# Dilated-group keys repacked as high and low side by side, with the score matmuls and mask/min step of `unit_b` rewritten to match

A Trainium2 kernel in Tile, reviewed for correctness before it was run.

## The reference

~~~python
import jax, jax.numpy as jnp
from jax import lax
import numpy as np
D_MODEL = 1024
BATCH = 1
SEQ = 512
DEPTH = 1
HEAD_DIM = 64
ROT_DIM = HEAD_DIM // 4
ROPE_THETA = 500000.0
BLOCK = 128
A_Q_HEADS = 16
A_KV_HEADS = 4
A_WINDOW = 128
B_GROUPS = ((128, 1), (512, 4), (2048, 16))
B_NG = len(B_GROUPS)
B_HEADS_PER_GROUP = 4
B_HEADS = B_NG * B_HEADS_PER_GROUP
A_Q_W = A_Q_HEADS * HEAD_DIM
A_KV_W = A_KV_HEADS * HEAD_DIM
B_W = B_HEADS * HEAD_DIM
SPLITS = (A_Q_W, A_Q_W + A_KV_W, A_Q_W + 2 * A_KV_W, A_Q_W + 2 * A_KV_W + B_W, A_Q_W + 2 * A_KV_W + 2 * B_W)
IN_W = A_Q_W + 2 * A_KV_W + 3 * B_W
A_OUT_W = A_Q_W
B_OUT_W = B_HEADS_PER_GROUP * HEAD_DIM
N_BRANCH = 2
D_FF = ((8 * D_MODEL // 3 + 255) // 256) * 256
DN_ALPHA = (2 * DEPTH) ** 0.25
DN_BETA = (8 * DEPTH) ** -0.25
LN_EPS = 1e-5
NEG = -1e30
kernel_name = "hybrid_gated_window_dilated_encoder_layer"
def layer_norm(x, g, b):
    xf = x.astype(jnp.float32)
    mu = xf.mean(-1, keepdims=True)
    var = jnp.square(xf - mu).mean(-1, keepdims=True)
    return ((xf - mu) * lax.rsqrt(var + LN_EPS) * g.astype(jnp.float32) + b.astype(jnp.float32)).astype(x.dtype)
def rope_partial(t, pos):
    half = ROT_DIM // 2
    inv = ROPE_THETA ** (-jnp.arange(half, dtype=jnp.float32) / half)
    ang = pos.astype(jnp.float32)[:, None] * inv[None, :]
    cos = jnp.cos(ang)[None, :, None, :].astype(t.dtype)
    sin = jnp.sin(ang)[None, :, None, :].astype(t.dtype)
    t1, t2, tp = t[..., :half], t[..., half:ROT_DIM], t[..., ROT_DIM:]
    return jnp.concatenate([t1 * cos - t2 * sin, t1 * sin + t2 * cos, tp], axis=-1)
def windowed_gqa_sink(q, k, v, sink):
    b, s, hq, dh = q.shape
    hkv = k.shape[2]
    g = hq // hkv
    nb = s // BLOCK
    pad = ((0, 0), (BLOCK, BLOCK), (0, 0), (0, 0))
    kp = jnp.pad(k, pad)
    vp = jnp.pad(v, pad)
    qg = q.reshape(b, s, hkv, g, dh)
    sk = sink.astype(jnp.float32).reshape(1, hkv, g, 1)
    scale = dh ** -0.5
    def block(i):
        start = i * BLOCK
        qb = lax.dynamic_slice_in_dim(qg, start, BLOCK, axis=1)
        kb = lax.dynamic_slice_in_dim(kp, start, 3 * BLOCK, axis=1)
        vb = lax.dynamic_slice_in_dim(vp, start, 3 * BLOCK, axis=1)
        qpos = start + jnp.arange(BLOCK)
        kpos = start - BLOCK + jnp.arange(3 * BLOCK)
        valid = (jnp.abs(kpos[None, :] - qpos[:, None]) <= A_WINDOW) & ((kpos >= 0) & (kpos < s))[None, :]
        sc = jnp.einsum('bqkgd,bskd->bkgqs', qb, kb).astype(jnp.float32) * scale
        sc = jnp.where(valid, sc, NEG)
        m = jnp.maximum(sc.max(-1), sk)
        p = jnp.exp(sc - m[..., None])
        den = p.sum(-1) + jnp.exp(sk - m)
        o = jnp.einsum('bkgqs,bskd->bqkgd', p, vb.astype(jnp.float32))
        o = o / den.transpose(0, 3, 1, 2)[..., None]
        return o.reshape(b, BLOCK, hq * dh)
    out = lax.map(block, jnp.arange(nb))
    return out.transpose(1, 0, 2, 3).reshape(b, s, hq * dh)
def dilated_mixture(q, k, v):
    b, s, ng, hg, dh = q.shape
    nb = s // BLOCK
    scale = dh ** -0.5
    qs = [q[:, :, gi] for gi in range(ng)]
    ks = [k[:, :, gi] for gi in range(ng)]
    vs = [v[:, :, gi] for gi in range(ng)]
    def block(i):
        start = i * BLOCK
        qpos = start + jnp.arange(BLOCK)
        outs, maxs, dens = [], [], []
        for gi, (w, d) in enumerate(B_GROUPS):
            n_side = (w // 2) // d
            offs = jnp.arange(-n_side, n_side + 1) * d
            idx = qpos[:, None] + offs[None, :]
            valid = (idx >= 0) & (idx < s)
            idx_c = jnp.clip(idx, 0, s - 1)
            qb = lax.dynamic_slice_in_dim(qs[gi], start, BLOCK, axis=1)
            kb = jnp.take(ks[gi], idx_c, axis=1)
            vb = jnp.take(vs[gi], idx_c, axis=1)
            sc = jnp.einsum('bqhd,bqjhd->bhqj', qb, kb).astype(jnp.float32) * scale
            sc = jnp.where(valid[None, None], sc, NEG)
            m = sc.max(-1)
            p = jnp.exp(sc - m[..., None])
            l = p.sum(-1)
            o = jnp.einsum('bhqj,bqjhd->bqhd', p, vb.astype(jnp.float32)) / l.transpose(0, 2, 1)[..., None]
            outs.append(o)
            maxs.append(m)
            dens.append(l)
        m_all = jnp.stack(maxs)
        l_all = jnp.stack(dens)
        wts = l_all * jnp.exp(m_all - m_all.max(0, keepdims=True))
        wts = wts / wts.sum(0, keepdims=True)
        o = (wts.transpose(0, 1, 3, 2)[..., None] * jnp.stack(outs)).sum(0)
        return o.reshape(b, BLOCK, hg * dh)
    out = lax.map(block, jnp.arange(nb))
    return out.transpose(1, 0, 2, 3).reshape(b, s, hg * dh)
def setup_inputs(seed: int = 0) -> dict:
    key = jax.random.key(seed)
    ks = jax.random.split(key, 16)
    f32 = jnp.float32
    n = lambda k, shape, sc: jax.random.normal(k, shape, f32) * sc
    x = jax.random.normal(ks[0], (BATCH, SEQ, D_MODEL), f32)
    w_in = n(ks[1], (DEPTH, D_MODEL, IN_W), D_MODEL ** -0.5)
    col_scale = np.ones((IN_W,), np.float32)
    col_scale[SPLITS[1]:SPLITS[2]] = DN_BETA
    col_scale[SPLITS[4]:] = DN_BETA
    w_in = w_in * jnp.asarray(col_scale)
    a_sink = n(ks[2], (DEPTH, A_Q_HEADS), 0.5)
    w_gate = n(ks[3], (DEPTH, D_MODEL, N_BRANCH * D_MODEL), D_MODEL ** -0.5)
    b_gate = n(ks[4], (DEPTH, N_BRANCH * D_MODEL), 0.1)
    w_br_a = n(ks[5], (DEPTH, A_OUT_W, D_MODEL), A_OUT_W ** -0.5)
    w_br_b = n(ks[6], (DEPTH, B_OUT_W, D_MODEL), B_OUT_W ** -0.5)
    w_out = n(ks[7], (DEPTH, D_MODEL, D_MODEL), DN_BETA * D_MODEL ** -0.5)
    ln1_g = 1.0 + n(ks[8], (DEPTH, D_MODEL), 0.02)
    ln1_b = n(ks[9], (DEPTH, D_MODEL), 0.02)
    w_ff_gate = n(ks[10], (DEPTH, D_MODEL, D_FF), D_MODEL ** -0.5)
    w_ff_up = n(ks[11], (DEPTH, D_MODEL, D_FF), D_MODEL ** -0.5)
    w_ff_down = n(ks[12], (DEPTH, D_FF, D_MODEL), DN_BETA * D_FF ** -0.5)
    ln2_g = 1.0 + n(ks[13], (DEPTH, D_MODEL), 0.02)
    ln2_b = n(ks[14], (DEPTH, D_MODEL), 0.02)
    return {"x": x, "w_in": w_in, "a_sink": a_sink, "w_gate": w_gate, "b_gate": b_gate,
            "w_br_a": w_br_a, "w_br_b": w_br_b, "w_out": w_out, "ln1_g": ln1_g, "ln1_b": ln1_b,
            "w_ff_gate": w_ff_gate, "w_ff_up": w_ff_up, "w_ff_down": w_ff_down,
            "ln2_g": ln2_g, "ln2_b": ln2_b}
def reference(x, w_in, a_sink, w_gate, b_gate, w_br_a, w_br_b, w_out, ln1_g, ln1_b,
              w_ff_gate, w_ff_up, w_ff_down, ln2_g, ln2_b):
    b, s, _ = x.shape
    pos = jnp.arange(s)
    h = x
    for l in range(DEPTH):
        proj = h @ w_in[l]
        qa, ka, va, qb, kb, vb = jnp.split(proj, SPLITS, axis=-1)
        qa = rope_partial(qa.reshape(b, s, A_Q_HEADS, HEAD_DIM), pos)
        ka = rope_partial(ka.reshape(b, s, A_KV_HEADS, HEAD_DIM), pos)
        va = va.reshape(b, s, A_KV_HEADS, HEAD_DIM)
        qb = rope_partial(qb.reshape(b, s, B_HEADS, HEAD_DIM), pos).reshape(b, s, B_NG, B_HEADS_PER_GROUP, HEAD_DIM)
        kb = rope_partial(kb.reshape(b, s, B_HEADS, HEAD_DIM), pos).reshape(b, s, B_NG, B_HEADS_PER_GROUP, HEAD_DIM)
        vb = vb.reshape(b, s, B_NG, B_HEADS_PER_GROUP, HEAD_DIM)
        o_a = windowed_gqa_sink(qa, ka, va, a_sink[l]).astype(h.dtype)
        o_b = dilated_mixture(qb, kb, vb).astype(h.dtype)
        gates = jax.nn.sigmoid(h @ w_gate[l] + b_gate[l])
        g_a, g_b = jnp.split(gates, N_BRANCH, axis=-1)
        mixed = g_a * (o_a @ w_br_a[l]) + g_b * (o_b @ w_br_b[l])
        y = mixed @ w_out[l]
        h = layer_norm(DN_ALPHA * h + y, ln1_g[l], ln1_b[l])
        f = (jax.nn.silu(h @ w_ff_gate[l]) * (h @ w_ff_up[l])) @ w_ff_down[l]
        h = layer_norm(DN_ALPHA * h + f, ln2_g[l], ln2_b[l])
    return h
_drawn_inputs = setup_inputs
def setup_inputs(seed=0):
    import zlib
    import numpy as np
    out = dict(_drawn_inputs(seed))
    spreads = {}
    factors = {'a_sink': 28.054,
     'w_gate': 5.626,
     'b_gate': 33.163,
     'w_br_a': 2.975,
     'w_br_b': 3.147,
     'ln1_g': 2.879,
     'ln1_b': 2.736,
     'ln2_g': 7.546,
     'ln2_b': 7.888}
    for name, (base, spread) in spreads.items():
        noise = np.random.default_rng([zlib.crc32(name.encode()), seed]).standard_normal(out[name].shape)
        drawn = base * np.exp(spread * noise) if base else spread * noise
        out[name] = __import__('jax').numpy.asarray(drawn.astype(out[name].dtype))
    for name, factor in factors.items():
        out[name] = (out[name] * factor).astype(out[name].dtype)
    return out
~~~

## The kernel before

This version passed the check below.

Parts that the change does not touch are left out, as marked.

~~~python
import heapq
from collections import deque
from contextlib import ExitStack
import concourse.bass as bass
import concourse.tile as tile
from concourse import mybir
from concourse._compat import with_exitstack
F32 = mybir.dt.float32
F32R = mybir.dt.float32r
BF16 = mybir.dt.bfloat16
AF = mybir.ActivationFunctionType
ALU = mybir.AluOpType
P = 128
S = 512
D = 1024
KD = D // P
DFF = 2816
NFF = DFF // P
NR = 4
ALPHA = 2.0 ** 0.25
LN_EPS = 1e-5
BIG = 3.0e38
U_KA = 0
U_QA = U_KA + 2
U_VA = U_QA + 8
U_QKB = U_VA + 2
U_V0 = U_QKB + 12
U_VB = U_V0 + 2
U_GATE = U_VB + 4
U_BRA = U_GATE + 16
U_BRB = U_BRA + 8
U_OUT = U_BRB + 2
U_FF = U_OUT + 8
U_DOWN = U_FF + 2 * NFF
N_UNITS = U_DOWN + NFF
PE, ACT, DVE, POOL, SP = "PE", "ACT", "DVE", "POOL", "SP"
HOP, HOP_PE, SAME = 0.20, 0.33, 0.11
BIAS = 0.2
SPARE, SPARE2 = 18, 8
BRANCHES = "a0 a1 a2 b0 a3 b1 b2 a4 b3 b4 a5 b5 b6 a6 b7 a7"
N_BEGIN = 2
N_HALF = 3
N_LAST1, N_LAST = 5, 4
BANKS = dict(dense=3, s=2, tb=2, o=1, d=8)
UNITS = 2
SPIN = 4
CUTS = ((0, 128), (128, 256), (256, 512))
FIRST = {("k", 0): (-1000, -998.2, -997.2), ("q", 0): (-998.8, -998.1, -997.1), ("v", 0): (-998.7, -998, -997),
# ... lines 49 to 52 left out
STEPS = {6 * c + f: [(c, n) for n in ns] for c in range(3)
         for f, ns in ((6, (0, 1)), (7, (2,)), (8, (3,)), (9, (4,)), (10, (5,)), (11, (6,))) if 6 * c + f < 22}
STEPS[21] = [(2, 4), (2, 5), (2, 6)]
ORDER = """
# ... lines 57 to 70 left out
class Program:
# ... lines 72 to 137 left out
    def run(self):
# ... lines 139 to 143 left out
        dma = [0.0, 0.0]
        def add(o):
            heapq.heappush(times, o.ready)
            for e, _ in o.alts:
# ... lines 148 to 233 left out
    def stuck(self, pending):
        raise RuntimeError("no operation can go on: " + str(self.used) + str(
            {e: [(o.prio, [b.keys for b in o.bufs if b.tile is None]) for o in v[:6]]
             for e, v in pending.items()}))
def act(n, psum=False, extra=0):
    return (0.052 if psum else 0.094) + 0.000833 * n + 0.093 * extra
def dve(n, fast=False, extra=0.0):
    return 0.069 + (0.00074 if fast else 0.00104) * n + extra
def pe(n):
    return max(0.11, 0.0133 + n / 2400)
@with_exitstack
def hybrid_layer(ctx: ExitStack, tc: tile.TileContext, wpack, xT, xtok, sink, bgate,
# ... lines 246 to 248 left out
    slab = ctx.enter_context(tc.tile_pool(name="slab", bufs=1))
    dram = ctx.enter_context(tc.tile_pool(name="dram", bufs=1, space=bass.MemoryType.DRAM))
    psum = ctx.enter_context(tc.tile_pool(name="psum", bufs=8, space=bass.MemoryType.PSUM))
    N_SLOT = 85 - 2 * N_TWO
# ... lines 253 to 261 left out
    def slot(dt=F32, cls=None):
        cls = cls or "gen"
        return Buf("slot", cls, lambda: slab.tile([P, S], dt, tag="slab", bufs=N_SLOT, name=name("sl")))
    def bank(cls):
        return Buf("bank", cls, lambda: psum.tile([P, S], F32, tag="bank", bufs=8, name=name("ps")))
    def two(dt=F32R):
        return Buf("two", None, lambda: slab.tile([P, 2, S], dt, tag="two", bufs=N_TWO, name=name("tw")))
    def x4():
        return Buf("x4", None, lambda: slab.tile([P, 4, S], F32R, tag="x4", bufs=4, name=name("x4")))
    def stats():
        return Buf("st", None, lambda: slab.tile([P, 96], F32, tag="st", bufs=4, name=name("st")))
    def fixed(shape, nm):
        b = Buf("fixed", None, None)
        b.tile = slab.tile(shape, F32, tag=nm, bufs=1, name=nm)
        return b
    def copy(eng, dst, src):
        if eng == ACT:
            nc.scalar.activation(dst, src, AF.Copy)
# ... lines 280 to 295 left out
    LOOK, LOOK_E, LOOK_W, LOOK_U, LOOK_T = 130.0, 80.0, 30.0, 15.0, (-300.0, -118.0, -114.5, -108.0)
# ... lines 297 to 331 left out
    warm = slab.tile([P, S], BF16, tag="warm", bufs=1, name="warm")
    warmb = Buf("fixed", None, None)
    warmb.tile = warm
    op([(DVE, 0.3)], lambda e: nc.vector.memset(warm, 0.0), writes=[warmb], abs_prio=-2000)
    wps = bank("tb")
    def spin(e):
        for i in range(2):
            mm(wps.t, warm[:, :P], warm, start=True, stop=True)
    for i in range(SPIN):
        op([(PE, 0.86)], spin, reads=[warmb], writes=[wps], abs_prio=-2000 + i)
    xh4, xl4 = [x4(), x4()], [x4(), x4()]
    xh = [lambda k=k: xh4[k // 4].t[:, k % 4] for k in range(KD)]
# ... lines 344 to 350 left out
    for j in range(KD):
        st, ap = slot(F32, "xs"), FIRST["x"][j]
        load(st, xT[j], abs_prio=ap)
        th, tl = xtok_of(j)
        op(cp_alts(S), lambda e, j=j, st=st: copy(e, xh[j](), st.t), reads=[st], writes=[th], abs_prio=ap)
        op([(DVE, dve(S))], lambda e, j=j, st=st: nc.vector.tensor_tensor(
            xl[j](), st.t, f32(xh[j]()), op=ALU.subtract), reads=[st, th], writes=[tl], abs_prio=ap)
    cosT, sinT, mA, mB = slot(), slot(), slot(), slot()
    for t_, src, ap in ((cosT, ropec, -119.5), (sinT, ropes, -119.4)):
        for i in range(8):
            op([(POOL, 1.0)], lambda e, t_=t_, i=i, src=src: nc.gpsimd.dma_start(t_.t[16 * i:16 * i + 16], src[0:16]),
               writes=[(t_, i)], abs_prio=ap, moves=0.1)
    load(mA, maska, abs_prio=-119.3, dst=lambda: mA.t[:, :384])
# ... lines 364 to 369 left out
    def feat_k(ps, wu, k, mov, toks, nk=KD, col=None, n0=0, n1=S):
        j, c = col(k) if col else (k // 4, (k % 4) * P)
        wh, wl = wu[j]
        mh, ml = mov[0][k], mov[1][k]
        def go(e):
            a, b = wh.t[:, c:c + P], wl.t[:, c:c + P]
            x0, x1 = mh()[:, n0:n1], ml()[:, n0:n1]
            o = ps.t[:, n0:n1]
            mm(o, a, x0, start=(k == 0), stop=False)
            mm(o, a, x1, start=False, stop=False)
            mm(o, b, x0, start=False, stop=(k == nk - 1))
        op([(PE, 3 * pe(n1 - n0))], go, reads=[wtok(wh, c), wtok(wl, c), *toks(k)], writes=[ps])
        pr.T += 3 * pe(n1 - n0)
    XM = (xh, xl)
    def feat_x(ps, wu):
        for k in range(KD):
            feat_k(ps, wu, k, XM, xtok_of)
    EV, NOW = -100.0, -300.0
    SHUF = [*range(8, 16), *range(0, 8), *range(24, 32), *range(16, 24)]
    class Turn:
        def __init__(self):
            self.m, self.t = [], slot()
        def add(self, ps, post, *args):
            raw, n = slot(), len(self.m)
            op(cp_alts(S, True), lambda e: copy(e, raw.t, ps.t), reads=[ps], writes=[raw], prio=EV)
            for hh in range(2):
                op([(SP, 0.1)], lambda e, a=64 * hh, d=32 * n + 16 * hh: nc.sync.dma_start(
                    self.t.t[d:d + 16], raw.t[a:a + 16]), reads=[raw], writes=[(self.t, n, hh)], prio=EV)
            heads = [tuple(slot(F32R) for _ in range(1 + (post is k_post))) for _ in range(2)]
            self.m.append((raw, heads, post, args))
            return [post.head(h, hh, *args) for hh, h in enumerate(heads)]
        def turn(self):
            n = len(self.m)
            t, w = self.t, slot()
            r = slice(0, 32 * n)
            toks = [(t, i, hh) for i in range(n) for hh in range(2)]
            op([(DVE, dve(S, extra=0.03))], lambda e: nc.vector.stream_shuffle(w.t[r], t.t[r], SHUF), reads=toks,
               writes=[w], prio=EV)
            op([(DVE, dve(S))], lambda e: nc.vector.tensor_tensor(t.t[r], t.t[r], cosT.t[r], op=ALU.mult),
               reads=[*toks, *[(cosT, i) for i in range(8)]], writes=[t], prio=EV)
            op([(DVE, dve(S))], lambda e: nc.vector.tensor_tensor(w.t[r], w.t[r], sinT.t[r], op=ALU.mult),
               reads=[w, *[(sinT, i) for i in range(8)]], writes=[w], prio=EV)
            op([(DVE, dve(S))], lambda e: nc.vector.tensor_tensor(t.t[r], t.t[r], w.t[r], op=ALU.add),
               reads=[t, w], writes=[t], prio=EV)
            for i, (raw, heads, post, args) in enumerate(self.m):
                for hh in range(2):
                    op([(SP, 0.1)], lambda e, raw=raw, a=64 * hh, d=32 * i + 16 * hh: nc.sync.dma_start(
                        raw.t[a:a + 16], t.t[d:d + 16]), reads=[t, raw], writes=[(raw, hh)], prio=EV)
                post(raw, heads, *args)
    def view(ap, nt, src):
        if nt == 0:
            return ap
        if src:
            return ap.rearrange("p (r t i) -> p t r i", r=4, t=nt)
        return ap.rearrange("p (t r i) -> p t r i", r=4, t=nt)
    def q_post(R, heads, nt, kv_half):
        for hh in range(2):
            a = 64 * hh
            hr = 64 * kv_half[hh]
            lr = 64 - hr
            t, = heads[hh]
            op(cp64(), lambda e, t=t, a=a, hr=hr: copy(
                e, view(t.t[hr:hr + 64], nt, False), view(R.t[a:a + 64], nt, True)),
               reads=[R, (R, hh)], writes=[(t, "h"), (t, "room")], prio=EV)
            op([(DVE, dve(S, extra=0.11))], lambda e, t=t, a=a, hr=hr, lr=lr: nc.vector.tensor_tensor(
                view(t.t[lr:lr + 64], nt, False), view(R.t[a:a + 64], nt, True),
                view(f32(t.t[hr:hr + 64]), nt, False), op=ALU.subtract),
               reads=[R, (R, hh), (t, "h")], writes=[(t, "l")], prio=EV)
    q_post.head = lambda h, hh, nt, kv_half: (h[0], 64 * kv_half[hh])
    def k_post(R, heads, nt):
        for hh in range(2):
            a, c = 64 * hh, 64 - 64 * hh
            t, kl = heads[hh]
            for d, key in ((a, "h"), (c, "d")):
                op(cp64(), lambda e, t=t, a=a, d=d: copy(
                    e, view(t.t[d:d + 64], nt, False), view(R.t[a:a + 64], nt, True)),
                   reads=[R, (R, hh)], writes=[(t, key), (kl, "room" + key)], prio=EV)
            op([(DVE, dve(S, extra=0.11))], lambda e, t=t, kl=kl, a=a: nc.vector.tensor_tensor(
                view(kl.t[a:a + 64], nt, False), view(R.t[a:a + 64], nt, True),
                view(f32(t.t[a:a + 64]), nt, False), op=ALU.subtract),
               reads=[R, (R, hh), (t, "h")], writes=[(kl, "h")], prio=EV)
            op(cp64(), lambda e, kl=kl, a=a, c=c: copy(e, kl.t[c:c + 64], f32(kl.t[a:a + 64])),
               reads=[(kl, "h")], writes=[(kl, "d")], prio=EV)
    k_post.head = lambda h, hh, nt: h
    def scores(o_of, q, qc, k, kc, n):
        (qt, hr), (kt, kl) = q, k
        def go():
            o = o_of()
            mm(o, qt.t[:, qc:qc + P], kt.t[:, kc:kc + n], start=True, stop=False, skip_group_check=True)
            mm(o, qt.t[:, qc:qc + P], kl.t[:, kc:kc + n], start=False, stop=True, skip_group_check=True)
        return go, [(qt, "h"), (qt, "l"), (kt, "h"), (kt, "d"), (kl, "h"), (kl, "d")]
    def turned_values(u, nt, turn_by=0, done=None):
        src = []
        w = S // nt
        for i in range(2):
            ps = done
            if i or not done:
                ps = bank("dense")
                feat_x(ps, unit(u + i))
            t = slot()
            def evac(e, t=t, ps=ps):
                s = view(ps.t, nt, True)
                if turn_by:
                    copy(e, view(t.t[:, turn_by * w:], nt - turn_by, False), s[:, :nt - turn_by])
                    copy(e, view(t.t[:, :turn_by * w], turn_by, False), s[:, nt - turn_by:])
                else:
                    copy(e, view(t.t, nt, False), s)
            op(cp_alts(S, True), evac, reads=[ps], writes=[t], prio=EV)
            src.append(t)
        res = []
        for b in range(NR):
            pb = bank("tb")
            def turn(e, pb=pb, b=b):
                for i in range(2):
                    nc.tensor.transpose(pb.t[:, i * P:(i + 1) * P], src[i].t[:, b * P:(b + 1) * P], ident.t)
            op([(PE, 0.22)], turn, reads=[*src, ident], writes=[pb])
            res.append(value_split(pb))
        return res
    def value_split(pb, c0=0):
        t = slot(F32R)
        v = lambda: t.t.rearrange("p (h c) -> p h c", h=4)
        s = lambda: pb.t[:, c0:c0 + 256].rearrange("p (h c) -> p h c", h=4)
        op(cp_alts(256, True), lambda e: copy(e, v()[:, :, 0:64], s()), reads=[pb],
           writes=[(t, "h"), (t, "room")], prio=EV)
        op([(DVE, dve(256))], lambda e: nc.vector.tensor_tensor(
            v()[:, :, 64:128], s(), f32(v()[:, :, 0:64]), op=ALU.subtract),
           reads=[pb, (t, "h")], writes=[(t, "l")], prio=EV)
        return t
    def vtok(t):
        return [(t, "h"), (t, "l")]
    def token_values():
        parts_ = []
        for k in range(KD):
# ... lines 503 to 506 left out
            split(st, h, l, prio=-LOOK, hold=[(l, "room")])
            parts_.append((h, l))
        res = ([], [])
        for r in range(NR):
            ps = bank("dense")
            for k in range(KD):
                wh, wl = parts_[k]
                def go(e, ps=ps, k=k, wh=wh, wl=wl, r=r):
                    a, b = xh[k]()[:, r * P:(r + 1) * P], xl[k]()[:, r * P:(r + 1) * P]
                    mm(ps.t, a, wh.t, start=(k == 0), stop=False)
                    mm(ps.t, a, wl.t, start=False, stop=False)
                    mm(ps.t, b, wh.t, start=False, stop=(k == KD - 1))
# ... lines 519 to 524 left out
    def normalise(p_of, tok, n, f_of, ftok):
        def go(e):
            if e == ACT:
                nc.scalar.activation(p_of(), p_of(), AF.Copy, scale=f_of())
# ... lines 529 to 531 left out
    def turned_probs(srcs, toks):
        pb = bank("tb")
        def go(e):
            for i, s in enumerate(srcs):
                nc.tensor.transpose(pb.t[:, i * P:(i + 1) * P], s(), ident.t)
        op([(PE, 0.37)], go, reads=[*toks, ident], writes=[pb])
        h, l = slot(F32R, "att"), slot(F32R, "att")
        op(cp_alts(S, True), lambda e: copy(e, h.t, pb.t), reads=[pb], writes=[h, (l, "room")])
        op([(DVE, dve(S))], lambda e: nc.vector.tensor_tensor(l.t, pb.t, f32(h.t), op=ALU.subtract),
           reads=[pb, h], writes=[l])
        return h, l
    oa2 = [two(F32) for _ in range(4)]
    obT = [slot(F32, "res") for _ in range(2)]
    def unit_a(g, b, qs, kk, vs):
# ... lines 546 to 548 left out
        U = Buf("unit", None, lambda: True)
        st = stats()
        ps_ = []
        for h in range(4):
            sb, p = bank("s"), slot(F32, "att")
            ps_.append(p)
            go, toks = scores(lambda sb=sb: sb.t[:, :n], qs[h], b * P, kk, kbs[0] * P, n)
            op([(PE, 2 * pe(n))], lambda e, go=go: go(), reads=toks + ([(U, 0)] if h else []),
               writes=[sb] + ([] if h else [(U, 0)]))
            c = 4 * g + h
            op([(POOL, 0.13)], lambda e, p=p, c=c: nc.gpsimd.tensor_copy(p.t[:, n:n + 1], nsink.t[:, c:c + 1]),
               reads=[nsink, (U, 0)], writes=[(p, "s")])
            op([(DVE, dve(n, extra=0.06))], lambda e, p=p, sb=sb, c=c, h=h: nc.vector.tensor_tensor_reduce(
                out=p.t[:, :n], in0=sb.t[:, :n], in1=mA.t[:, m0:m0 + n], scale=-0.125,
                scalar=nsink.t[:, c:c + 1], op0=ALU.add, op1=ALU.min, accum_out=st.t[:, h:h + 1]),
               reads=[sb, mA, nsink, (p, "s")], writes=[p, (st, "m", h)])
            exps.append(op([(ACT, act(n + 1, extra=2))], lambda e, p=p, h=h: nc.scalar.activation(
                p.t[:, :n + 1], p.t[:, :n + 1], AF.Exp, bias=st.t[:, h:h + 1], scale=-1.0,
                accum_out=st.t[:, 4 + h:5 + h]), reads=[p, (st, "m", h)], writes=[p, (st, "l", h)]))
        op([(DVE, 0.12)], lambda e: nc.vector.reciprocal(st.t[:, 8:12], st.t[:, 4:8]),
           reads=[(st, "l", h) for h in range(4)], writes=[(st, "r")])
        for h in range(4):
            normalise(lambda h=h: ps_[h].t[:, :n], ps_[h], n, lambda h=h: st.t[:, 8 + h:9 + h], (st, "r"))
        o = bank("o")
        for j, kb in enumerate(kbs):
            hh, ll = turned_probs([lambda h=h, j=j: ps_[h].t[:, j * P:(j + 1) * P] for h in range(4)], ps_)
            def pv(e, j=j, kb=kb, hh=hh, ll=ll):
                v = vs[kb].t.rearrange("p (h c) -> p h c", h=4)[:, g, :]
                mm(o.t, v, hh.t, start=(j == 0), stop=False)
                mm(o.t, v, ll.t, start=False, stop=(j == len(kbs) - 1))
            op([(PE, 2 * pe(S))], pv, reads=[hh, ll, *vtok(vs[kb])], writes=[o])
        t = slot(F32, "att")
        op(cp_alts(S, True), lambda e: copy(e, t.t[0:64], o.t[64:128]), reads=[o], writes=[t])
        def add(e):
            for a in range(2):
                dst = oa2[g].t[64 * a:64 * a + 64].rearrange("p m (r t i) -> p m r t i", r=4, t=4)[:, :, :, b]
                x, y = [v[0:64].rearrange("p (m a r i) -> p m a r i", m=2, a=2, r=4)[:, :, a] for v in (o.t, t.t)]
                nc.vector.tensor_tensor(dst, x, y, op=ALU.add)
        lasts.append(op([(DVE, 0.67)], add, reads=[o, t, (U, 0)], writes=[(oa2[g], b)]))
    def unit_b(hs, q, k, v0, v1, v2):
        U = Buf("unit", None, lambda: True)
        st = stats()
        pn = [slot(F32, "att"), slot(F32, "att")]
        pd = [slot(F32, "att"), slot(F32, "att")]
        win = [(64, 256), (0, 256), (0, 256), (0, 192)]
        def zero(e):
            nc.gpsimd.memset(pn[0].t[:, 0:64], 0.0)
            nc.gpsimd.memset(pn[1].t[:, 448:512], 0.0)
        op([(POOL, 0.3)], zero, reads=[(q[2][0], "l"), (k[2][1], "d")], writes=[(pn[0], "z"), (pn[1], "z"), (U, 0)])
        for half in range(2):
            sb = bank("s")
            gos, toks = [], []
            for b in (2 * half, 2 * half + 1):
                w0, w1 = win[b]
                c = (b % 2) * 256
                go, tk = scores(lambda sb=sb, c=c, w0=w0, w1=w1: sb.t[:, c + w0:c + w1],
                                q[0], b * P, k[0], b * P - 64 + w0, w1 - w0)
                gos.append(go)
                toks += tk
            op([(PE, 4 * pe(256))], lambda e, gos=gos: [g() for g in gos], reads=toks + [(U, 0)], writes=[sb])
            for b in (2 * half, 2 * half + 1):
                w0, w1 = win[b]
                c = (b % 2) * 256
                op([(DVE, dve(256, extra=0.06))], lambda e, sb=sb, b=b, c=c, w0=w0, w1=w1, half=half:
                   nc.vector.tensor_tensor_reduce(
                       out=pn[half].t[:, c + w0:c + w1], in0=sb.t[:, c + w0:c + w1], in1=mB.t[:, w0:w1],
                       scale=-0.125, scalar=BIG, op0=ALU.add, op1=ALU.min, accum_out=st.t[:, b:b + 1]),
                   reads=[sb, mB, (pn[half], "z")], writes=[(pn[half], b), (st, "m", b)])
                exps.append(op([(ACT, act(256, extra=2))], lambda e, b=b, c=c, w0=w0, w1=w1, half=half:
                            nc.scalar.activation(
                                pn[half].t[:, c + w0:c + w1], pn[half].t[:, c + w0:c + w1], AF.Exp,
                                bias=st.t[:, b:b + 1], scale=-1.0, accum_out=st.t[:, 16 + b:17 + b]),
                    reads=[(pn[half], b), (st, "m", b)], writes=[(pn[half], b), (st, "l", b)]))
        for half in range(2):
            sb = bank("s")
            gos, toks = [], []
            for r in (2 * half, 2 * half + 1):
                for g in (1, 2):
                    c = (r % 2) * 256 + (g - 1) * P
                    go, tk = scores(lambda sb=sb, c=c: sb.t[:, c:c + P], q[g], r * P, k[g], r * P, P)
                    gos.append(go)
                    toks += tk
            op([(PE, 8 * pe(P))], lambda e, gos=gos: [g() for g in gos], reads=toks + [(U, 0)], writes=[sb])
            for r in (2 * half, 2 * half + 1):
                c = (r % 2) * 256
                op([(DVE, dve(256, extra=0.06))], lambda e, sb=sb, r=r, c=c, half=half:
                   nc.vector.tensor_tensor_reduce(
                       out=pd[half].t[:, c:c + 256], in0=sb.t[:, c:c + 256], in1=mB.t[:, 256:512],
                       scale=-0.125, scalar=BIG, op0=ALU.add, op1=ALU.min, accum_out=st.t[:, 4 + r:5 + r]),
                   reads=[sb, mB], writes=[(pd[half], r), (st, "m", 4 + r)])
                exps.append(op([(ACT, act(256, extra=2))], lambda e, r=r, c=c, half=half: nc.scalar.activation(
                    pd[half].t[:, c:c + 256], pd[half].t[:, c:c + 256], AF.Exp, bias=st.t[:, 4 + r:5 + r],
                    scale=-1.0, accum_out=st.t[:, 20 + r:21 + r]),
                    reads=[(pd[half], r), (st, "m", 4 + r)], writes=[(pd[half], r), (st, "l", 4 + r)]))
        for r in range(NR):
            def cross(e, r=r):
                for b in range(NR):
                    x, y = slice(32 * b, 32 * b + 32), slice(32 * r, 32 * r + 32)
                    nc.gpsimd.tensor_copy(st.t[x, 12 + r:29 + r:16], st.t[y, b:17 + b:16])
                    nc.gpsimd.tensor_copy(st.t[y, 8 + b:25 + b:16], st.t[x, 4 + r:21 + r:16])
            op([(POOL, 2.07)], cross, reads=[(st, w, i) for w in "ml" for i in range(8)],
               writes=[(st, "x", r)])
        def merge1(e):
            t = st.t
            nc.vector.tensor_tensor(t[:, 32:40], t[:, 0:8], t[:, 8:16], op=ALU.min)
            nc.vector.tensor_tensor(t[:, 40:48], t[:, 32:40], t[:, 0:8], op=ALU.subtract)
            nc.vector.tensor_tensor(t[:, 48:56], t[:, 32:40], t[:, 8:16], op=ALU.subtract)
        def merge2(e):
            t = st.t
            nc.vector.tensor_tensor(t[:, 56:72], t[:, 40:56], t[:, 16:32], op=ALU.mult)
            nc.vector.tensor_tensor(t[:, 72:80], t[:, 56:64], t[:, 64:72], op=ALU.add)
            nc.vector.reciprocal(t[:, 80:88], t[:, 72:80])
            nc.vector.tensor_tensor(t[:, 88:96], t[:, 40:48], t[:, 80:88], op=ALU.mult)
        op([(DVE, 0.5)], merge1, reads=[(st, "x", r) for r in range(NR)], writes=[(st, "d")])
        exps.append(op([(ACT, 0.12)], lambda e: nc.scalar.activation(st.t[:, 40:56], st.t[:, 40:56], AF.Exp),
                       reads=[(st, "d")], writes=[(st, "d")]))
        op([(DVE, 0.74)], merge2, reads=[(st, "d")], writes=[(st, "f")])
        for b in range(NR):
            half, c = b // 2, (b % 2) * 256
            w0, w1 = win[b]
            normalise(lambda half=half, c=c, w0=w0, w1=w1: pn[half].t[:, c + w0:c + w1], (pn[half], b), 256,
                      lambda b=b: st.t[:, 88 + b:89 + b], (st, "f"))
        for r in range(NR):
            half, c = r // 2, (r % 2) * 256
            normalise(lambda half=half, c=c: pd[half].t[:, c:c + 256], (pd[half], r), 256,
                      lambda r=r: st.t[:, 92 + r:93 + r], (st, "f"))
        o = bank("o")
        for g, vs in ((1, v1), (2, v2)):
            hh, ll = turned_probs(
                [lambda r=r, g=g: pd[r // 2].t[:, (r % 2) * 256 + (g - 1) * P:(r % 2) * 256 + g * P]
                 for r in range(NR)], [(pd[r // 2], r) for r in range(NR)])
            def pv(e, g=g, vs=vs, hh=hh, ll=ll):
                for r in range(NR):
                    v = vs[r].t.rearrange("p (h c) -> p h c", h=4)[:, hs, :]
                    c = slice(r * P, (r + 1) * P)
                    mm(o.t[:, c], v, hh.t[:, c], start=(g == 1 and r == 0), stop=False, skip_group_check=True)
                    mm(o.t[:, c], v, ll.t[:, c], start=False, stop=False, skip_group_check=True)
            op([(PE, 8 * pe(P))], pv, reads=[hh, ll] + [x for t in vs for x in vtok(t)], writes=[o])
        def window(b, low):
            half, c = b // 2, (b % 2) * 256 + (0 if low else P)
            return lambda: pn[half].t[:, c:c + P]
        for ms in ((1, 2), (3, 0)):
            srcs, toks = [], []
            for m in ms:
                prs = [(m - 1, False), (m, True)] if m else [(0, True), (3, False)]
                for b, low in prs:
                    srcs.append(window(b, low))
                    toks += [(pn[b // 2], b), (pn[b // 2], "z")]
            hh, ll = turned_probs(srcs, toks)
            def pv(e, ms=ms, hh=hh, ll=ll):
                for n, m in enumerate(ms):
                    v = v0[m].t.rearrange("p (h c) -> p h c", h=4)[:, hs, :]
                    dst = o.t.rearrange("p (r b i) -> p r b i", r=4, b=4)
                    dst = dst[:, :, m - 1:m + 1] if m else dst[:, :, 0:4:3]
                    for part in (hh, ll):
                        src = part.t[:, n * 256:(n + 1) * 256].rearrange("p (b r i) -> p r b i", b=2, r=4)
                        mm(dst, v, src, start=False, stop=(m == 0 and part is ll), skip_group_check=True)
            op([(PE, 4 * pe(256))], pv, reads=[hh, ll] + [x for m in ms for x in vtok(v0[m])], writes=[o])
        t = slot(F32, "att")
        op(cp_alts(S, True), lambda e: copy(e, t.t[0:64], o.t[64:128]), reads=[o], writes=[t])
        a = 64 * (hs % 2)
        lasts.append(op([(DVE, dve(S))], lambda e: nc.vector.tensor_tensor(
            obT[hs // 2].t[a:a + 64], o.t[0:64], t.t[0:64], op=ALU.add),
            reads=[o, t, (U, 0)], writes=[(obT[hs // 2], hs % 2)]))
    gz = {}
    away = {}
    def gate(f, put=False):
        ps = bank("dense")
        feat_x(ps, unit(U_GATE + f))
        t = slot()
        gz[f] = t
        op([(ACT, act(S, True, 1))], lambda e: nc.scalar.activation(t.t, ps.t, AF.Identity, bias=bg.t[:, f:f + 1]),
           reads=[ps, bg], writes=[t], prio=EV)
        if put:
            d = Buf("dram", None, lambda: dram.tile([P, S], F32, name=name("gz")))
            op([(SP, 0.73)], lambda e: nc.sync.dma_start(d.t, t.t), reads=[t], writes=[d], prio=EV)
            away[f] = d
    def dense(u, *post):
        ps = bank("dense")
        feat_x(ps, unit(u))
        return env["turn"].add(ps, *post)
    psk, psq, psv = bank("dense"), bank("dense"), bank("dense")
    for k in range(KD):
        for w, ps in (("k", psk), ("q", psq), ("v", psv)):
            feat_k(ps, [first[w, 0], first[w, 1]], k, XM, xtok_of)
    env = {"gate": 0, "qs": {}, "ks": {}, "turn": Turn()}
    ka = env["turn"].add(psk, k_post, 4)
    qa = env["turn"].add(psq, q_post, 4, (0, 0))
    load(mB, maskb, prio=0)
    def step(w):
        if w == "T":
            env["turn"].turn()
            env["turn"] = Turn()
        elif w == "VA":
            env["va"] = turned_values(U_VA, 4, 0, psv)
        elif w[0] == "q":
            i = int(w[1])
            kv = (i // 2) % 2
            qa.extend(dense(U_QA + i, q_post, 4, (kv, kv)))
        elif w == "k1":
            ka.extend(dense(U_KA + 1, k_post, 4))
        elif w[0] == "A":
            g = int(w[1])
            for b in range(NR):
                unit_a(g, b, qa[4 * g:4 * g + 4], ka[g], env["va"])
        elif w[0] in "gG":
            for _ in range(int(w[1:] or 1)):
                gate(env["gate"], w[0] == "G")
                env["gate"] += 1
        elif w[0] in "QK":
            pair, g = int(w[1]), int(w[2])
            u = U_QKB + 6 * pair + 2 * g + (w[0] == "K")
            if w[0] == "Q":
                env["qs"][pair, g] = dense(u, q_post, 4 if g == 0 else 0, (0, 1))
            else:
                env["ks"][pair, g] = dense(u, k_post, 8 if g == 0 else 0)
        elif w == "V0":
            env["v0"] = turned_values(U_V0, 8, 1)
        elif w == "V":
            env["v1"], env["v2"] = token_values()
        elif w[0] == "B":
            hs = int(w[1])
            unit_b(hs, [env["qs"][hs // 2, g][hs % 2] for g in range(3)],
                   [env["ks"][hs // 2, g][hs % 2] for g in range(3)], env["v0"], env["v1"], env["v2"])
    for w in ORDER.split():
        step(w)
    def free_all(e):
        pr.limits.update(gen=N_SLOT - N_WS2 - N_WHL, ws=N_WS2, whl=N_WHL1)
        pr.spare = SPARE2
    op([(POOL, 0.0)], free_all, after=lasts)
    def split_of(src, toks, prio=0.0):
        h, l = slot(F32R), slot(F32R)
        src = src if callable(src) else lambda b=src: b.t
        op(cp_alts(S), lambda e: copy(e, h.t, src()), reads=toks, writes=[h, (l, "room")], prio=prio)
        op([(DVE, dve(S))], lambda e: nc.vector.tensor_tensor(l.t, src(), f32(h.t), op=ALU.subtract),
           reads=[*toks, h], writes=[l], prio=prio)
        return h, l
    def moving(parts):
        return ([lambda p=p: p[0].t for p in parts], [lambda p=p: p[1].t for p in parts])
    for f, d in away.items():
# ... lines 789 to 791 left out
    for f in range(16):
        op([(ACT, act(S))], lambda e, f=f: nc.scalar.activation(gz[f].t, gz[f].t, AF.Sigmoid),
           reads=[gz[f]], writes=[gz[f]], after=exps)
    sa = [split_of(lambda t=t, m=m: t.t[:, m], [(t, b) for b in range(NR)], -20) for t in oa2 for m in range(2)]
    MA = moving(sa)
# ... lines 797 to 799 left out
    def branch(w):
        f = int(w[1])
        ps = bank("dense")
        if w[0] == "a":
            wu = unit(U_BRA + f)
# ... lines 805 to 807 left out
        else:
# ... lines 809 to 812 left out
            g, o = gz[8 + f], gz[f]
        m = op([(DVE, dve(S))], lambda e: nc.vector.tensor_tensor(g.t, g.t, ps.t, op=ALU.mult),
               reads=[g, ps], writes=[g], prio=EV)
        if f in half:
            op([(DVE, dve(S))], lambda e: nc.vector.tensor_tensor(g.t, g.t, o.t, op=ALU.add),
               reads=[g, o], writes=[g], prio=EV)
            sm[f] = split_of(g, [g], EV)
        half.add(f)
        return m
    half = set()
    words = BRANCHES.split()
    for i, w in enumerate(words):
        if "b" in w and not wb:
            sb_ = [split_of(t, [(t, 0), (t, 1)], -20) for t in obT]
            MB = moving(sb_)
# ... lines 828 to 842 left out
    def tok_major(nk, last, us_of, u0, g, b, finish, fine, alpha=ALPHA):
        acc = {(t, j): bank("d") for t in range(NR) for j in range(2)}
        def kmm(k, t, j, c0, c1, us, wu):
            wh, wl = wu[j]
            ps = acc[t, j]
            def go(e):
                a0, a1 = us[0].t[:, t * P:(t + 1) * P], us[1].t[:, t * P:(t + 1) * P]
                o = ps.t[:, c0:c1]
# ... lines 851 to 902 left out
        pr.urgent = False
    def copy_by_act(dst, src, n, ps, reads, writes, prio=EV):
        op([(ACT, act(n, ps))], lambda e: copy(ACT, dst(), src()), reads=reads, writes=writes, prio=prio)
    h1h4, h1l4 = [x4(), x4()], [x4(), x4()]
    h1f = {(j, n): [slot(), slot()] for j in range(2) for n in range(2)}
    def turn_h1(t, j, c0, c1, tok):
        pb = bank("tb")
        z = xt[t, j]
        def go(e):
            for kk in range(4):
                nc.tensor.transpose(pb.t[:, kk * P:(kk + 1) * P], z.t[:, kk * P:(kk + 1) * P], ident.t)
# ... lines 914 to 936 left out
    HP = S // 2
    LO, HI = slice(0, HP), slice(HP, S)
    su, uf = {}, {}
    silus = {}
    def tt(dst, x, y, o, reads, writes, w=HP, prio=EV):
        op([(DVE, dve(w))], lambda e: nc.vector.tensor_tensor(dst(), x(), y(), op=o), reads=reads, writes=writes,
           prio=prio)
    def parts(h, l, src, reads, n, prio, whole=True):
        copy_by_act(h[0], src, n, False, reads, [h[1], l[2]], prio)
        tt(l[0], src, lambda: f32(h[0]()), ALU.subtract, [*reads, h[1]], [l[1]], n, prio)
    def hl(st, prio):
        h, l = slot(F32R, "whl"), slot(F32R, "whl")
        parts((lambda: h.t, h), (lambda: l.t, l, (l, "room")), lambda: st.t, [st], S, prio)
        return h, l
    TP = {}
# ... lines 952 to 998 left out
    class Quad:
# ... lines 1000 to 1023 left out
        def product(self, s, b, ps, tok, c, first):
            h, l = self.A[s]
            bh, bl, toks = tokens_of(b)
            def go(e, ks=range(4)):
                o = ps.t[:, c]
                for k in ks:
# ... lines 1030 to 1068 left out
    class Chunk:
        STEPS = (("A12", "B21", "x", True, [(0, 0)]), ("A11", "B11", "y", True, [(0, 0)]),
# ... lines 1071 to 1076 left out
        def fetch(self, i, r, j):
            st = Buf("slot", ("gen", "wf"), lambda: slab.tile([P, S], F32, tag="slab", bufs=N_SLOT, name=name("wf")))
# ... lines 1079 to 1130 left out
        def step(self, n):
# ... lines 1132 to 1134 left out
            for a in range(2):
# ... lines 1136 to 1138 left out
                for m in range(N_PAIR):
                    (ah, al, toks), w = forms[m], wh[m]
                    def go(e, ps=ps, ah=ah, al=al, w=w, a=a, m=m):
                        x0, x1 = ah()[:, a * P:(a + 1) * P], al()[:, a * P:(a + 1) * P]
                        mm(ps.t, x0, w[0].t, start=(first and m == 0), stop=False, skip_group_check=True)
# ... lines 1144 to 1158 left out
    STAGES = (("A11", "A12"), ("S1",), ("S2",), ("S3",), ("S4",), ("A22",))
    H = N_HALF
# ... lines 1161 to 1251 left out
def kernel(x, w_in, a_sink, w_gate, b_gate, w_br_a, w_br_b, w_out, ln1_g, ln1_b,
# ... lines 1253 to 1273 left out
    for name, v in feeds.items():
        v = np.ascontiguousarray(v)
        arrays[name] = v
        args.append(nc.dram_tensor(name, v.shape, mybir.dt.from_np(v.dtype), kind="ExternalInput").ap())
    out = nc.dram_tensor("out", (4, 128, 1024), F32, kind="ExternalOutput").ap()
# ... lines 1279 to 1284 left out
~~~

## The change

For the two dilated groups, each key tile now holds the high part and the low residue of two residue classes side by side. One matmul per group then streams both against the same stationary query, and one weight load replaces two. The high scores land in the first half of a PSUM bank and the low scores in the second. VectorE adds the mask to the high half, then adds the low half while scaling and taking the row minimum. Group 0 keeps `k_post` and its two-matmul `scores`.

~~~diff
--- before.py
+++ after.py
@@ -394,9 +394,9 @@
             op(cp_alts(S, True), lambda e: copy(e, raw.t, ps.t), reads=[ps], writes=[raw], prio=EV)
             for hh in range(2):
                 op([(SP, 0.1)], lambda e, a=64 * hh, d=32 * n + 16 * hh: nc.sync.dma_start(
                     self.t.t[d:d + 16], raw.t[a:a + 16]), reads=[raw], writes=[(self.t, n, hh)], prio=EV)
-            heads = [tuple(slot(F32R) for _ in range(1 + (post is k_post))) for _ in range(2)]
+            heads = [tuple(slot(F32R) for _ in range(2 - (post is q_post))) for _ in range(2)]
             self.m.append((raw, heads, post, args))
             return [post.head(h, hh, *args) for hh, h in enumerate(heads)]
         def turn(self):
             n = len(self.m)
@@ -450,8 +450,23 @@
                reads=[R, (R, hh), (t, "h")], writes=[(kl, "h")], prio=EV)
             op(cp64(), lambda e, kl=kl, a=a, c=c: copy(e, kl.t[c:c + 64], f32(kl.t[a:a + 64])),
                reads=[(kl, "h")], writes=[(kl, "d")], prio=EV)
     k_post.head = lambda h, hh, nt: h
+    def k_sides(R, heads):
+        for hh in range(2):
+            a, c = 64 * hh, 64 - 64 * hh
+            for i, t in enumerate(heads[hh]):
+                src = lambda i=i: R.t[a:a + 64, 256 * i:256 * i + 256].rearrange("p (r c) -> p r c", r=2)
+                at = lambda d, x, t=t: t.t[d:d + 64].rearrange("p (r x c) -> p r x c", r=2, x=2)[:, :, x]
+                for d, key in ((a, "h"), (c, "d")):
+                    op([(ACT, act(256, extra=1.3)), (DVE, 0.26)], lambda e, d=d, src=src, at=at: copy(e, at(d, 0), src()),
+                       reads=[R, (R, hh)], writes=[(t, key)], prio=EV)
+                op([(DVE, dve(256, extra=0.08))], lambda e, src=src, at=at, a=a: nc.vector.tensor_tensor(
+                    at(a, 1), src(), f32(at(a, 0)), op=ALU.subtract), reads=[R, (R, hh), (t, "h")],
+                   writes=[(t, "l")], prio=EV)
+                op([(ACT, act(256, extra=1.3)), (DVE, 0.26)], lambda e, at=at, a=a, c=c: copy(
+                    e, at(c, 1), f32(at(a, 1))), reads=[(t, "l")], writes=[(t, "m")], prio=EV)
+    k_sides.head = lambda h, hh: h
     def scores(o_of, q, qc, k, kc, n):
         (qt, hr), (kt, kl) = q, k
         def go():
             o = o_of()
@@ -593,9 +608,9 @@
         win = [(64, 256), (0, 256), (0, 256), (0, 192)]
         def zero(e):
             nc.gpsimd.memset(pn[0].t[:, 0:64], 0.0)
             nc.gpsimd.memset(pn[1].t[:, 448:512], 0.0)
-        op([(POOL, 0.3)], zero, reads=[(q[2][0], "l"), (k[2][1], "d")], writes=[(pn[0], "z"), (pn[1], "z"), (U, 0)])
+        op([(POOL, 0.3)], zero, reads=[(q[2][0], "l"), (k[2][1], "m")], writes=[(pn[0], "z"), (pn[1], "z"), (U, 0)])
         for half in range(2):
             sb = bank("s")
             gos, toks = [], []
             for b in (2 * half, 2 * half + 1):
@@ -619,24 +634,27 @@
                                 pn[half].t[:, c + w0:c + w1], pn[half].t[:, c + w0:c + w1], AF.Exp,
                                 bias=st.t[:, b:b + 1], scale=-1.0, accum_out=st.t[:, 16 + b:17 + b]),
                     reads=[(pn[half], b), (st, "m", b)], writes=[(pn[half], b), (st, "l", b)]))
         for half in range(2):
-            sb = bank("s")
-            gos, toks = [], []
-            for r in (2 * half, 2 * half + 1):
-                for g in (1, 2):
-                    c = (r % 2) * 256 + (g - 1) * P
-                    go, tk = scores(lambda sb=sb, c=c: sb.t[:, c:c + P], q[g], r * P, k[g], r * P, P)
-                    gos.append(go)
-                    toks += tk
-            op([(PE, 8 * pe(P))], lambda e, gos=gos: [g() for g in gos], reads=toks + [(U, 0)], writes=[sb])
             for r in (2 * half, 2 * half + 1):
                 c = (r % 2) * 256
+                sb = bank("s")
+                def go(e, sb=sb, r=r, c=c):
+                    for g in (1, 2):
+                        mm(sb.t.rearrange("p (x g c) -> p x g c", x=2, g=2)[:, :, g - 1],
+                           q[g][0].t[:, r * P:(r + 1) * P],
+                           k[g][r // 2].t[:, c:c + 256].rearrange("p (x c) -> p x c", x=2),
+                           start=True, stop=True, skip_group_check=True)
+                toks = [(q[g][0], w) for g in (1, 2) for w in "hl"] + [(k[g][r // 2], w) for g in (1, 2) for w in "hdlm"]
+                op([(PE, 2 * pe(256))], go, reads=toks + [(U, 0)], writes=[sb])
+                op([(DVE, dve(256))], lambda e, sb=sb, c=c, half=half: nc.vector.tensor_tensor(
+                    pd[half].t[:, c:c + 256], sb.t[:, 0:256], mB.t[:, 256:512], op=ALU.add), reads=[sb, mB],
+                   writes=[(pd[half], r)])
                 op([(DVE, dve(256, extra=0.06))], lambda e, sb=sb, r=r, c=c, half=half:
                    nc.vector.tensor_tensor_reduce(
-                       out=pd[half].t[:, c:c + 256], in0=sb.t[:, c:c + 256], in1=mB.t[:, 256:512],
+                       out=pd[half].t[:, c:c + 256], in0=sb.t[:, 256:512], in1=pd[half].t[:, c:c + 256],
                        scale=-0.125, scalar=BIG, op0=ALU.add, op1=ALU.min, accum_out=st.t[:, 4 + r:5 + r]),
-                   reads=[sb, mB], writes=[(pd[half], r), (st, "m", 4 + r)])
+                   reads=[sb, (pd[half], r)], writes=[(pd[half], r), (st, "m", 4 + r)])
                 exps.append(op([(ACT, act(256, extra=2))], lambda e, r=r, c=c, half=half: nc.scalar.activation(
                     pd[half].t[:, c:c + 256], pd[half].t[:, c:c + 256], AF.Exp, bias=st.t[:, 4 + r:5 + r],
                     scale=-1.0, accum_out=st.t[:, 20 + r:21 + r]),
                     reads=[(pd[half], r), (st, "m", 4 + r)], writes=[(pd[half], r), (st, "l", 4 + r)]))
@@ -760,9 +778,9 @@
             u = U_QKB + 6 * pair + 2 * g + (w[0] == "K")
             if w[0] == "Q":
                 env["qs"][pair, g] = dense(u, q_post, 4 if g == 0 else 0, (0, 1))
             else:
-                env["ks"][pair, g] = dense(u, k_post, 8 if g == 0 else 0)
+                env["ks"][pair, g] = dense(u, k_sides) if g else dense(u, k_post, 8)
         elif w == "V0":
             env["v0"] = turned_values(U_V0, 8, 1)
         elif w == "V":
             env["v1"], env["v2"] = token_values()
~~~

## The check

The check is the build for the chip, then a run in the instruction-level simulator with its race detector on. The run must end, and the outputs must be finite and agree with the reference within bounds. The ways it can end:

A. it passes
B. a data race: two accesses to the same memory (SBUF, PSUM or DRAM) that nothing orders, a PSUM bank conflict among them
C. a semaphore race: a wait that different increments can meet, or an increment or clear that is not ordered with a wait and can change what the wait sees
D. deadlock or hang: instructions wait on each other for ever, whether the build finds the cycle, the simulator stops, or the run times out
E. NaN or inf turns up in an output or on the way
F. wrong values: finite, but they differ from the reference by more than the check allows
G. a read of memory that was never written or still holds another tile's data, or an access out of bounds
H. the build refuses the kernel: no space, an operand or instruction that the hardware rules do not allow, or a check of the builder such as low-precision accumulation
I. the chip stops the program with an error

## The review, before the run

**Key packing, `k_sides` (least trusted).** All bodies handed to `op` are deferred. `Program.run` picks the operations later, and `Buf.t` has no tile until then (`b.tile is None` in `stuck`). For that reason neighbouring loop bodies bind their loop variables, as in `lambda e, t=t, a=a, d=d` in `k_post`.

In `k_sides`, `src = lambda i=i: R.t[a:a + 64, 256 * i:256 * i + 256]...` binds `i` but not `a`. `a` is a local of `k_sides`, reassigned by `a, c = 64 * hh, 64 - 64 * hh`. When any body runs, the loop has ended and `a` is 64. Passing `src=src` into the outer lambdas does not freeze it.

Tracing the two heads:
- hh=1: `src()` is `R.t[64:128]`, which is correct.
- hh=0: `src()` is also `R.t[64:128]`. Destinations are right, because `d`, `a` and `c` are bound there. Rows 0:64 and 64:128 of head 0's tiles therefore receive head 1's keys. The residue `at(a, 1) = src() - at(a, 0)` is consistent with that wrong high part, so nothing becomes NaN.

Head 0 also waits only on `(R, 0)`, so it may read rows 64:80 before their rotated values return under `(R, 1)`. Tile still orders the real accesses, so this is another wrong value and not a race.

The effect is that heads hs=0 and hs=2 of groups 1 and 2 score their queries against the neighbouring head's keys. That is 4 of the 12 head-group pairs. Values `v1`, `v2` and the group-0 scores stay correct, so the softmax is finite but weights the wrong positions. The mixture weights `st[88:96]` shift as well. The error reaches `obT`, is multiplied by `w_br_b` (factor 3.147), and passes through both layer norms. It is far above rounding, and the high/low splits suggest a tight bound.

**Closed suspicions**
- Slots: `range(2 - (post is q_post))` gives 1 for q and 2 for `k_post` and `k_sides`. The counts are unchanged.
- Coverage: `at` writes x=0 and x=1 on both partition halves, 2×128 columns each. All 128×512 elements are written, under tokens h, d, l, m, and the score op reads all four.
- Indices: tile `r // 2`, columns `(r % 2) * 256 + [0:128 | 128:256]`, match the `(r x c)` packing.
- Output view: `(x g c)` puts high g1, g2 in 0:256 and low in 256:512. This matches `mB.t[:, 256:512]`.
- PSUM bits: both matmuls use `start=True, stop=True` on disjoint columns. The Trainium skill's PSUM page says a starting matmul clears flags over the bank, not data. Nothing accumulates, so both halves survive.
- Algebra: the query tile carries high and low on its two 64-row halves and the keys are duplicated. high + mask + low, times -0.125, equals the old value.
- In-place reduce: `out` and `in1` are the same elements, one input is PSUM and one SBUF. The preceding add is on the same engine and tracked by `(pd[half], r)`.
- Banks: four `s` banks per unit instead of two, taken one per r and released after two VectorE reads. The limit of 2 still lets them rotate.
- `zero` now reads `(k[2][1], "m")`, which `k_sides` does write for tile 1.
- Cross-partition operands: for hh=0 the subtract reads rows 64.. and 0... `q_post` with `(kv, kv)` already does this in the passing version, so no refusal is expected.
- Closures in the score loop bind `sb`, `r`, `c`, `half`; `g` is local to `go`.
- Deadlock: the "room" reservation is gone, but each tile's low part lives in the same tile as its high part. Less is held half-finished than before.

Chances: A 4, B 1, C 0, D 3, E 1, F 88, G 1, H 2, I 0.

Forecast: F.

## The result

The version gave wrong values.

~~~text
output 0 (1, 512, 1024): relative error 4.804e-02 (under 2e-2 is asked for); farthest at (0, 18, 592): 6.135955810546875 for 3.6537535190582275
~~~

## The repair

A later version passed the same check. Against the failing version:

~~~diff
--- before.py
+++ after.py
@@ -449,19 +449,19 @@
                 view(f32(t.t[a:a + 64]), nt, False), op=ALU.subtract),
                reads=[R, (R, hh), (t, "h")], writes=[(kl, "h")], prio=EV)
             op(cp64(), lambda e, kl=kl, a=a, c=c: copy(e, kl.t[c:c + 64], f32(kl.t[a:a + 64])),
                reads=[(kl, "h")], writes=[(kl, "d")], prio=EV)
     k_post.head = lambda h, hh, nt: h
     def k_sides(R, heads):
         for hh in range(2):
             a, c = 64 * hh, 64 - 64 * hh
             for i, t in enumerate(heads[hh]):
-                src = lambda i=i: R.t[a:a + 64, 256 * i:256 * i + 256].rearrange("p (r c) -> p r c", r=2)
+                src = lambda i=i, a=a: R.t[a:a + 64, 256 * i:256 * i + 256].rearrange("p (r c) -> p r c", r=2)
                 at = lambda d, x, t=t: t.t[d:d + 64].rearrange("p (r x c) -> p r x c", r=2, x=2)[:, :, x]
                 for d, key in ((a, "h"), (c, "d")):
                     op([(ACT, act(256, extra=1.3)), (DVE, 0.26)], lambda e, d=d, src=src, at=at: copy(e, at(d, 0), src()),
                        reads=[R, (R, hh)], writes=[(t, key)], prio=EV)
                 op([(DVE, dve(256, extra=0.08))], lambda e, src=src, at=at, a=a: nc.vector.tensor_tensor(
                     at(a, 1), src(), f32(at(a, 0)), op=ALU.subtract), reads=[R, (R, hh), (t, "h")],
                    writes=[(t, "l")], prio=EV)
                 op([(ACT, act(256, extra=1.3)), (DVE, 0.26)], lambda e, at=at, a=a, c=c: copy(
                     e, at(c, 1), f32(at(a, 1))), reads=[(t, "l")], writes=[(t, "m")], prio=EV)
~~~

## Why

The fault is one line of `k_sides`:

`src = lambda i=i: R.t[a:a + 64, 256 * i:256 * i + 256].rearrange("p (r c) -> p r c", r=2)`

It binds `i` as a default but leaves `a` free. `a` is a local of `k_sides`, set at the top of each head trip by `a, c = 64 * hh, 64 - 64 * hh`. It is 0 at hh=0 and 64 at hh=1, and it stays 64 after the loop.

The function given to `op` does not run when `op` is called. Operations wait in `run`, which pushes their ready times on a heap (`heapq.heappush(times, o.ready)`), and `stuck` prints buffers with `b.tile is None`. The bodies therefore run after both trips of `k_sides` have ended. The call `src()` then reads the final `a`, so it returns `R.t[64:128, ...]` for both heads.

The outer lambdas bind `src=src`. That fixes which function is called, not the value of `a` inside it. The destinations do bind their offsets (`d=d`, `a=a`, `c=c`), so only the source is wrong:

- Head hh=1 wanted rows 64 to 127 and got them.
- Head hh=0 wanted rows 0 to 63 and got rows 64 to 127, which are head 1's keys. They went into both of its tiles, at correct destination partitions.

The residue for hh=0 is `src()` minus a high part that also came from those rows, so nothing blows up. Every element of the tiles is written, and the build accepted all operands.

`dense(u, k_sides)` is used for groups 1 and 2 of each pair. The `B` branch of `step` picks `[hs % 2]` of them, so heads 0 and 2 score their queries against the neighbouring head's keys in both dilated groups. That is four of the twelve head-group pairs.

Their row minima, sums and mixture weights are finite but wrong. The error travels through `obT`, the branch projection and the layer norms to the output: relative error 4.804e-02 where under 2e-2 is asked for.

The repair changes only that line, adding the default: `lambda i=i, a=a:`. Each `src` now keeps the offset of its own head, so head 0 reads rows 0 to 63. This also makes the token `(R, hh)`, on which the readers wait, match the rows they read. It cures the fault rather than hiding it. The packing, the two matmuls per residue class, the add and the reduce stay as they were, and the version passes, so this check finds no fault in those parts.

Two things stay unsettled. No run compares single heads, so the share of the error from each is not shown. Of the two return tokens, head 0 waited only on `(R, 0)`, so it may have read rows 64 to 79 before head 1's rotated values returned. Whether that happened in the failing run is not shown.

## On a chip

If the instructions run to the end, a chip would probably give the same wrong values, because head 0's copies and subtracts simply read partitions 64 to 127 where 0 to 63 were meant.

The late `a` has a second effect: the two SBUF inputs of head 0's subtract start at partitions 64 and 0. The Trainium skill's page "VectorE: DVE Perf Modes" says that such an instruction can hang together with a later Vector instruction that does not wait for it, and that the compiler back end refuses a `tensor_tensor` whose SBUF inputs start at different partitions. The build in this check did not refuse it, and `q_post` in the passing version has the same kind of operands where `kv_half[hh]` differs from `hh`. With the repair, both inputs of the subtract in `k_sides` start at the same partition.

This rests on the code and that page; no run on a chip is shown.

## The review in hindsight

The review was right in both letter and cause. The deciding step was to ask when the bodies run and then check each free variable: "`src = lambda i=i: ...` binds `i` but not `a`", followed by "Passing `src=src` into the outer lambdas does not freeze it." Working out hh=0 and hh=1 separately showed that one head stayed correct and that the other received finite, self-consistent keys from its neighbour, which separates F from E and G.

One flaw is small. "four `s` banks per unit instead of two" counts only the dilated half of the unit. Group 0 takes two more, so the totals are six against four. The conclusion that the banks still rotate was not affected. "Far above rounding" was correct, though the margin was modest: 4.804e-02 against a bound of 2e-2.

## What to carry to other kernels

When a kernel builder stores function bodies and runs them later, check every free variable of every lambda that a loop creates, including helper lambdas called from inside other lambdas. Binding the helper as a default argument does not bind the variables the helper itself reads. Trace the first and last trip separately: an offset that is late-bound to a loop local and not reassigned afterwards is right on the last trip and wrong on every earlier trip whose offset differs, and it can yield finite, plausible values that raise no error.
